# A change to a kernel

A Trainium2 kernel in Tile. Each change is traced through the code before it is run; then its result is given, and at the end why.

## The inputs

From the reference program:

~~~python
D_MODEL = 1024
BATCH = 1
SEQ = 256
DEPTH = 2
MLA_HEADS = 8
MLA_NOPE = 64
MLA_ROPE = 32
MLA_QK = MLA_NOPE + MLA_ROPE
MLA_V = 64
MLA_Q_RANK = 384
MLA_KV_RANK = 256
ROPE_BASE = 10000.0
Q_BLOCK = 128
GLA_HEADS = 4
GLA_DK = 64
GLA_DV = 128
GLA_GATE_RANK = 16
GLA_TAU = 16.0
GLA_CHUNK = 64
S5_CH = 512
S5_GROUP = 16
S5_GROUPS = S5_CH // S5_GROUP
S5_STATE = 64
S5_DT_MIN = 0.001
S5_DT_MAX = 0.1
N_BRANCH = 3
BRANCH_W = 512
D_FF = 4 * D_MODEL
EPS = 1e-6
IN_SIZES = (MLA_Q_RANK, MLA_KV_RANK, MLA_ROPE,
            GLA_HEADS * GLA_DK, GLA_HEADS * GLA_DK, GLA_HEADS * GLA_DV, GLA_GATE_RANK, GLA_HEADS * GLA_DV,
            S5_CH,
            N_BRANCH * D_MODEL)
D_IN = sum(IN_SIZES)
DEPTH_2 = 1
HEAD_DIM = 64
HEADS_PER_GROUP = 8
DILATED_GROUPS = ((128, 1), (512, 4), (2048, 16))
N_GROUPS = len(DILATED_GROUPS)
N_ATTN_HEADS = N_GROUPS * HEADS_PER_GROUP
ATTN_W = N_ATTN_HEADS * HEAD_DIM
ATTN_OUT_W = HEADS_PER_GROUP * HEAD_DIM
BLOCK = 128
RMS_EPS = 1e-6
def setup_inputs(seed=0):
    out = dict(first_inputs(seed))
    for name, value in second_inputs(seed + 1).items():
        if name != "x":
            out[name + "_2"] = value
    return out
def setup_inputs(seed=0):
    import zlib
    import numpy as np
    out = dict(_drawn_inputs(seed))
    spreads = {}
    factors = {'mla_q_norm_g': 8.0,
     'mla_kv_norm_g': 8.0,
     'mla_q_head_g': 8.0,
     'mla_k_head_g': 8.0,
     'gla_b_gate': 2.752,
     'gla_out_g': 5.876,
     's5_lam_re': 64.0,
     's5_b_re': 3.423,
     's5_b_im': 3.375,
     's5_c_re': 3.444,
     's5_c_im': 3.448,
     's5_b_glu': 48.772,
     'gate_b': 8.0,
     'rel_bias_table_2': 8.005,
     'b_glu_2': 18.075,
     'b_dw_2': 9.731,
     'b_conv_ln_2': 18.719,
     'b_conv_out_2': 12.407,
     'g_post_ffn_2': 8.524,
     'g_pre_mix_2': 6.216,
     'g_conv_ln_2': 6.663,
     'g_post_mix_2': 7.252}
    for name, (base, spread) in spreads.items():
        noise = np.random.default_rng([zlib.crc32(name.encode()), seed]).standard_normal(out[name].shape)
        drawn = base * np.exp(spread * noise) if base else spread * noise
        out[name] = __import__('jax').numpy.asarray(drawn.astype(out[name].dtype))
    for name, factor in factors.items():
        out[name] = (out[name] * factor).astype(out[name].dtype)
    return out
~~~

## The kernel

This version passes the check below. Parts that the changes do not touch are left out, as marked.

~~~python
import math
from contextlib import ExitStack
import numpy as np
import concourse.bass as bass
import concourse.tile as tile
from concourse import mybir
from concourse._compat import with_exitstack
F32 = mybir.dt.float32
F32R = mybir.dt.float32r
U32 = mybir.dt.uint32
AF = mybir.ActivationFunctionType
OP = mybir.AluOpType
AX = mybir.AxisListType
P = 128
S = 256
D = 1024
EPS = 1e-6
NEG = -1e30
BIG = 3.0e38
PI = math.pi
# ... lines 21 to 24 left out
TWO_PI_LO = 2.0 * math.pi - 6.28125
GELU_C = math.sqrt(2.0 / math.pi)
# ... lines 27 to 34 left out
def _pp_cols():
    cols, n = {}, 0
    for l in range(2):
        for name, w in _PP1:
            cols[name, l] = (n, n + w)
            n += w
    for name, w in _PP2:
        cols[name] = (n, n + w)
        n += w
    return cols, n
PP_COLS, PP_N = _pp_cols()
_CST = [("ident", 128), ("ones", 128), ("cmask", 256), ("gmask", 128), ("reset", 256), ("iota", 64),
        ("cos", 32), ("sin", 32)]
CST_COLS = {}
# ... lines 49 to 53 left out
def f_blocks(w, l, c0, nk, n=1):
    return [(w, l, k, c0 + P * j, c0 + P * (j + 1)) for j in range(n) for k in range(nk)]
def t_blocks(w, l, ks, c0, c1):
    return [(w, l, k, c0, c1) for k in ks]
# ... lines 58 to 61 left out
    return out
def blk_w(b):
    return b[1] if b[0] is None else b[4] - b[3]
class Plan:
# ... lines 66 to 71 stand in the diff
        self.items.append((blocks, fn))
    def do(self, fn):
        self.items.append((None, fn))
    def step(self, gen, n=1, pri=0):
# ... lines 76 to 88 left out
    def units(self):
        return [b for b, _ in self.items if b is not None]
# ... lines 91 to 104 left out
def make(k, tc, ins, out, dbg=None):
    nc = tc.nc
    plan = Plan()
    k.nc, k.tc = nc, tc
# ... lines 109 to 116 stand in the diff
    def mm_f(ps, H, L, aH, aL, nk, off=0, m=P):
        for i in range(nk):
            w = slice((off + i) * m, (off + i + 1) * m)
            nc.tensor.matmul(ps, H[:, w], aH[:, i, :], start=(i == 0), stop=False)
            nc.tensor.matmul(ps, H[:, w], aL[:, i, :], start=False, stop=False)
            nc.tensor.matmul(ps, L[:, w], aH[:, i, :], start=False, stop=(i == nk - 1))
    def mm_t(ps, aH, aL, ki, t, H, L, cols, start, stop):
# ... lines 124 to 130 stand in the diff
        o = sm(n, f"rsq{n}") if out is None else out
        nc.gpsimd.tensor_tensor(o, m, k.mhalf[:, 0:1].to_broadcast([P, n]), op=OP.pow)
        return o
    def mm_tile():
        return k.ps_mm.tile([P, 512], F32, tag="mm", name="mm")
    def acc_tile():
        return k.ps_acc.tile([P, 512], F32, tag="acc", name="acc")
    def tr_tile():
        return k.ps_tr.tile([P, 512], F32, tag="tr", name="tr")
    def t4(name="t4", shape=(P, 1024), dt=F32):
        return k.main.tile(list(shape), dt, tag="t4", name=name)
    def t2(name="t2", shape=(P, 512), dt=F32):
        return k.main.tile(list(shape), dt, tag="t2", name=name)
    def t1(name="t1", shape=(P, 256), dt=F32):
        return k.main.tile(list(shape), dt, tag="t1", name=name)
    def behind(first, second):
        tc.add_manual_dep(second.ins, first.ins.name,
                          mybir.DependencyInfo(mybir.DependencyClass.Sync, mybir.DependencyReason.DATA))
    def dump(name, ap):
        if dbg is not None and name in dbg:
            nc.sync.dma_start(dbg[name], ap)
    def dump_x(name):
        if dbg is not None and name in dbg:
            for t in range(2):
                nc.sync.dma_start(dbg[name][:, t, :], k.xt[t])
    k.__dict__.update(split=split, mm_f=mm_f, mm_t=mm_t, sm=sm, rsq=rsq, mm_tile=mm_tile,
                      behind=behind, acc_tile=acc_tile, tr_tile=tr_tile, t4=t4, t2=t2, t1=t1, dump=dump, dump_x=dump_x)
    return plan
def norm_rs(k, ss, eps=EPS * D):
    m = k.sm(1, "nm")
    k.nc.vector.tensor_scalar(m, ss[:, 0:1], ss[:, 1:2], eps, op0=OP.add, op1=OP.add)
    return k.rsq(m, 1)
def transpose_half(k, t, q, src, g, dst):
    nc = k.nc
    ts = slice(t * P, (t + 1) * P)
    ps = {"m": k.mm_tile, "a": k.acc_tile, "t": k.tr_tile}[NT[2 * t + q]]()
    for j in range(4):
        c = q * 4 + j
# ... lines 169 to 175 stand in the diff
def sumsq(k, src_half, ss, h):
    junk = k.nrm.tile([P, 512], F32, tag="junk", name="junk")
    k.nc.scalar.activation(junk, src_half, AF.Square, accum_out=ss[:, h:h + 1])
def raw_pair(k):
# ... lines 180 to 182 left out
def pair_of(h):
    return lambda c: (h[0], h[1], c)
def x_half(t, h, k):
    return k.xt[t][:, h * 512:(h + 1) * 512]
def residual_raw(k, t, accs, scale, g, dst):
    nc = k.nc
    with k.tc.high_priority(PRI_N):
        for h in range(2):
            xs = x_half(t, h, k)
            if scale is None:
# ... lines 193 to 195 left out
            transpose_half(k, t, h, k.xt[t], g, dst)
def token_ss(k, t):
    ss = k.sm(2, f"ss{t}")
    for h in range(2):
        sumsq(k, x_half(t, h, k), ss, h)
    return ss
def norm_full(k, t, rsn, ss, gb, dst):
    nc = k.nc
    rs = norm_rs(k, ss)
    nc.vector.tensor_scalar(rsn[:, t:t + 1], rs, math.sqrt(D), None, op0=OP.mult)
    xn = k.nrm.tile([P, D], F32, tag="xn", name="xn")
    nc.vector.scalar_tensor_tensor(xn, k.xt[t], rsn[:, t:t + 1], gb, op0=OP.mult, op1=OP.mult)
    for q in range(2):
        transpose_half(k, t, q, xn, None, dst)
def row_tile(k, i, name):
    gb = k.t4(name)
    k.nc.sync.dma_start(gb, k.ins["rows"][i:i + 1, :].partition_broadcast(P))
    return gb
def post_residual(k, t, accs, gb, eps=EPS * D):
    nc = k.nc
    ss = k.sm(2, "ssp")
# ... lines 217 to 220 left out
    sumsq(k, accs[0], ss, 0)
    scaled(0)
    sumsq(k, accs[1], ss, 1)
    rs = norm_rs(k, ss, eps)
    scaled(1)
    for h in range(2):
        xs = x_half(t, h, k)
        nc.vector.scalar_tensor_tensor(xs, ag[h], rs, xs, op0=OP.mult, op1=OP.add)
        yield h, slice(h * 512, (h + 1) * 512), xs
def spill_x(k, t):
    k.nc.sync.dma_start(k.xd[t], k.xt[t])
def full_norm(k, st, row, h):
    gb = row_tile(k, row, "gnorm")
    st.rsn = k.small.tile([P, 2], F32, tag="rsn", name="rsn")
    for t in range(2):
        norm_full(k, t, st.rsn, token_ss(k, t), gb, pair_of(h))
    st.hrs = k.small.tile([P, 2], F32, tag="hrs", name="hrs")
    k.nc.vector.tensor_scalar(st.hrs, st.rsn, 0.5, None, op0=OP.mult)
def load_x(k, src):
    k.xt = []
    for t in range(2):
        x = k.t4(f"x{t}")
        k.nc.sync.dma_start(x, src[t])
        k.xt.append(x)
def new_h(k):
    hH = k.act.tile([P, 8, S], F32R, tag="hH", name="hH")
    hL = k.act.tile([P, 8, S], F32R, tag="hL", name="hL")
    return hH, hL
def s5_setup(k, l, st):
    nc = k.nc
    pp = k.pp
# ... lines 252 to 255 left out
    def raw(name, i):
# ... lines 257 to 259 left out
    st.c, st.cs = raw("s5c", 2), raw("s5cs", 3)
    b, bs = raw("s5b", 0), raw("s5bs", 1)
# ... lines 262 to 272 left out
    st.f, st.r, st.ET, st.F = f, r, {}, {}
# ... lines 274 to 308 left out
    st.EL = sp.tile([P, 2, 4, 16, 2], F32, tag="EL", name="EL")
    for c in range(2):
        nc.scalar.activation(st.EL[:, 0, :, :, c], LR, AF.Copy)
        nc.scalar.activation(st.EL[:, 1, :, :, c], LI, AF.Copy, scale=(-1.0, 1.0)[c])
    for x, c in ((st.c, 1), (st.cs, 0)):
        xv = x.rearrange("p (j c) i -> p c j i", c=2)[:, c]
        nc.scalar.activation(xv, xv, AF.Copy, scale=-1.0)
    st.b, st.bs = b, bs
# ... lines 317 to 319 left out
    nc.vector.tensor_tensor(bu, bs, bcl(kb[:, 1], 16), op=OP.mult)
    nc.vector.tensor_add(b, bt, bu)
    for c in range(2):
        nc.scalar.activation(bs.rearrange("p (j c) i -> p c j i", c=2)[:, c],
                             b.rearrange("p (j c) i -> p c j i", c=2)[:, 1 - c], AF.Copy)
    yield
def s5_powers(k, st, name, nk, x, xs, ct, op):
    nc = k.nc
    js = slice(8 * ct, 8 * ct + 8)
    def lam(c):
        return bcl4(st.EL[:, c, 0:nk].rearrange("p k j c -> p (j c) k", c=2)[:, js], 16)
    o = k.t2(name, (P, 8, nk, 16))
    t = k.t2(name + "t", (P, 8, nk, 16))
    nc.vector.tensor_tensor(o, bck(x[:, js], nk), lam(0), op=OP.mult)
    nc.vector.tensor_tensor(t, bck(xs[:, js], nk), lam(1), op=OP.mult)
    nc.vector.tensor_tensor(o, o, t, op=op)
    return o
# ... lines 337 to 368 stand in the diff
    yield
def s5_tables(k, st):
    nc = k.nc
    def v(name):
# ... lines 373 to 394 left out
    st.Sn = k.t4("Sn", (P, 16, 64))
    nc.scalar.activation(st.Sn, rm, AF.Sin, scale=-TWO_PI_DN)
    nc.scalar.activation(ph, rm, AF.Sin, scale=PI)
    nc.scalar.activation(ph, ph, AF.Square)
    nc.scalar.activation(ph, ph, AF.Copy, scale=-2.0, bias=1.0)
    st.C = ph
    nc.vector.tensor_tensor(rm, bcm(k.reset[:, 0:64], 16), bcl(r4, 64), op=OP.mult)
    st.D = rm
    yield
def s5_tile_run(k, l, st, ct, prep):
    nc = k.nc
    js = slice(4 * ct, 4 * ct + 4)
    ps = k.tr_tile()
    for q in range(4):
        for kk in range(4):
            nc.tensor.matmul(ps[32 * kk:32 * kk + 32, 64 * q:64 * q + 64], k.ident[:, 32 * q:32 * q + 32],
                             st.su[:, ct, 3 - kk, :], start=True, stop=True)
    us = k.t1("s5us", (P, 4, 64))
    nc.scalar.activation(us.rearrange("p a b -> p (a b)"), ps[:, :S], AF.Copy)
    ps = k.acc_tile()
    for q in range(4):
        E = st.ET[2 * ct + q // 2][:, q % 2]
# ... lines 417 to 429 left out
    for c in range(2):
        nc.vector.tensor_tensor_scan(g[:, c], st.D[:, js].rearrange("p q n -> p (q n)"), a[:, c], 0.0,
# ... lines 432 to 440 left out
    F = st.F.pop(ct)
    if not prep:
        s5_expand(k, k.s5F[:, :, 1:5], F)
    ps = k.acc_tile()
    su = st.su[:, ct].rearrange("p s n -> p (s n)")
# ... lines 446 to 459 left out
    for ct in range(4):
# ... lines 461 to 466 left out
    st.y = k.t4("s5y", (P, 4, S))
    for ct in range(4):
# ... lines 469 to 480 left out
    st.g2 = k.t4("s5g2", (P, 4, S))
    nc.vector.scalar_tensor_tensor(st.g2, w, 1.0, y, op0=OP.add, op1=OP.mult)
    st.gH = k.t4("s5gH", (P, 4, S), F32R)
    st.gL = k.t4("s5gL", (P, 4, S), F32R)
    k.split(st.gH, st.gL, st.g2, 0.5)
    st.oH = k.t4("s5oH", (P, 4, S), F32R)
    st.oL = k.t4("s5oL", (P, 4, S), F32R)
def s5_glu_tile(k, l, st, n, H, L, off):
    nc = k.nc
    ps = k.mm_tile()
# ... lines 491 to 496 left out
def gla(k, l, st):
    nc = k.nc
    pp = k.pp
    bg = pp("bgate", l)
    ps = k.acc_tile()
# ... lines 502 to 530 left out
    ps = k.tr_tile()
    for tt in range(2):
# ... lines 533 to 537 left out
    for par in range(2):
        ps = k.acc_tile()
        psv = ps.rearrange("p (a b c) -> p a b c", a=2, b=2)
        rows = slice(64 * par, 64 * par + 64)
        for tt in range(2):
# ... lines 543 to 545 left out
        for tt in range(2):
# ... lines 547 to 568 left out
    st.goH = k.t4("goH", (P, 4, S), F32R)
    st.goL = k.t4("goL", (P, 4, S), F32R)
# ... lines 571 to 574 left out
    for par in range(2):
        rows = slice(64 * par, 64 * par + 64)
        todo = [(tt, T, half) for tt in range(2) for T in range(2) for half in range(2)]
        for tt, T, half in todo:
# ... lines 579 to 582 left out
        for tt, T, half in todo:
# ... lines 584 to 588 left out
    for tt in range(2):
        ss = k.sm(4, "gss")
# ... lines 591 to 610 left out
    ps = k.tr_tile()
# ... lines 612 to 619 left out
    st.rs = k.small.tile([P, 4], F32, tag="mla_rs", name="mla_rs")
    k.rsq(m, 4, st.rs)
    st.rs2 = k.small.tile([P, 4], F32, tag="mla_rs2", name="mla_rs2")
# ... lines 623 to 625 left out
    ps = k.tr_tile()
# ... lines 627 to 630 left out
    st.ssk = k.sm(2, "ssk")
# ... lines 632 to 634 left out
    st.kr = k.small.tile([P, 2, 32], F32, tag="kr", name="kr", bufs=1)
# ... lines 636 to 644 left out
    st.gA, st.gB = [], []
# ... lines 646 to 657 left out
def mla_q_evac(k, l, st, t, ps):
# ... lines 659 to 662 left out
    ss = k.sm(4, "qss")
    nc.vector.tensor_reduce(ss, sq, axis=AX.X, op=OP.add)
    nc.vector.tensor_scalar(ss, ss, st.rs2[:, t:t + 1], 1.0 / 96, op0=OP.mult, op1=OP.mult)
    nc.vector.tensor_scalar(ss, ss, EPS, None, op0=OP.add)
# ... lines 667 to 671 left out
    rb = k.small.tile([P, 4, 32], F32, tag="ropeb", name="ropeb")
# ... lines 673 to 678 left out
def mla_kv_evac(k, l, st, t, ps, v):
# ... lines 680 to 683 left out
    ss = k.sm(4, "kss")
    nc.vector.tensor_reduce(ss, sq, axis=AX.X, op=OP.add)
# ... lines 686 to 693 left out
    nc.scalar.activation(v, psv[:, :, 64:128], AF.Copy, scale=st.rs[:, 2 + t:3 + t])
    return kn
def mla_attn(k, l, st, hf):
    nc = k.nc
    scale = 96.0 ** -0.5
    for pr in range(2):
        qk = []
        for src, g in ((st.qn[hf], "qhg"), (st.kn[hf], "khg")):
            ps = k.tr_tile()
            for hh in range(2):
                for t in range(2):
                    nc.tensor.transpose(ps[0:96, (2 * hh + t) * P:(2 * hh + t + 1) * P],
                                        src[t][:, 2 * pr + hh, :], k.ident)
            dst = k.t2("mla_T", (P, 2, S))
            nc.scalar.activation(dst[0:96].rearrange("p a b -> p (a b)"), ps[0:96], AF.Copy,
                                 scale=k.pp(g, l)[0:96, :])
            qk.append(dst)
        yield
        qT, kT = qk
        po = k.acc_tile()
        pb = []
        for hh in range(2):
            ps = k.acc_tile()
# ... lines 717 to 735 left out
        for hh in range(2):
            pt = k.tr_tile()
            for b in range(3):
                nc.tensor.transpose(pt[:, b * P:(b + 1) * P], pb[hh][:, b * P:(b + 1) * P], k.ident)
            pTs.append(k.t2("mla_pT"))
            last = nc.scalar.activation(pTs[hh][:, 0:384], pt[:, 0:384], AF.Copy)
        yield
        for j, (o, cs) in enumerate((((slice(0, S)), slice(0, S)), (slice(P, S), slice(S, 3 * P)))):
            for hh in range(2):
                k.behind(last, nc.tensor.matmul(po[64 * hh:64 * hh + 64, o], st.v[:, j, 4 * hf + 2 * pr + hh, :],
                                                pTs[hh][:, cs], start=(j == 0), stop=(j == 1)))
        yield
        k.split(st.moH[:, 2 * hf + pr], st.moL[:, 2 * hf + pr], po[:, 0:S])
        yield
class TAcc:
    def __init__(self, k, n, hold=None):
        self.k, self.n, self.hold = k, n, HOLD if hold is None else hold
        self.accs = [[k.acc_tile() for _ in range(2)] for _ in range(2)]
        self.held = []
    def mm(self, u, t, aH, aL, ki, H, L, hs=(0, 1)):
        for h in hs:
            self.k.mm_t(self.accs[t][h], aH, aL, ki, t, H, L, slice(h * 512, (h + 1) * 512),
                        u == 0, u == self.n - 1)
    def unit(self, u, aH, aL, ki, H, L):
        self.mm(u, 0, aH, aL, ki, H, L)
        if u < self.n - self.hold:
            self.mm(u, 1, aH, aL, ki, H, L)
        else:
            self.held.append((u, 1, aH, aL, ki, H, L))
    def finish(self):
        for h in range(2):
# ... lines 767 to 773 stand in the diff
        def run(H, L):
            if u == 0:
                box["ps"] = [k.acc_tile(), k.acc_tile()]
            for j in range(2):
                aH, aL, i = src()(2 * u + j)
                k.mm_t(box["ps"][0], aH, aL, i, 0, H, L, slice(512 * j, 512 * j + 512),
                       u == 0 and j == 0, u == 3 and j == 1)
            held.append((u, H, L))
            if u == 3:
                evac(0, box["ps"][0])
                for uu, HH, LL in held:
                    for j in range(2):
                        aH, aL, i = src()(2 * uu + j)
                        k.mm_t(box["ps"][1], aH, aL, i, 1, HH, LL, slice(512 * j, 512 * j + 512),
                               uu == 0 and j == 0, uu == 3 and j == 1)
                evac(1, box["ps"][1])
        return run
# ... lines 791 to 798 stand in the diff
        H, L = k.t4("fH4", (P, 4, S), F32R), k.t4("fL4", (P, 4, S), F32R)
        for n in range(4):
            hid[n] = (H[:, n:n + 1], L[:, n:n + 1])
        hid["4"] = H, L
    H, L = hid["4"]
    ts = slice(t * P, (t + 1) * P)
    ps = k.tr_tile()
# ... lines 806 to 811 stand in the diff
        k.mm_f(ps[:, :S], H, L, st.hH, st.hL, nk)
        with k.tc.high_priority(PRI_E):
            evac(ps)
    plan.unit(blocks, run)
def plan_layer(k, plan, l, st, st_next, row_next):
    nc = k.nc
    def gv_evac(t, ps):
        if t == 0:
            st.gv = k.t4("gv", (P, 2, 512))
        nc.scalar.activation(st.gv[:, t], ps, AF.Copy, scale=st.rsn[:, t:t + 1])
# ... lines 822 to 828 stand in the diff
        th = k.t2("grth")
        nc.scalar.activation(th, ps, AF.Tanh, scale=st.hrs[:, t:t + 1])
        nc.vector.scalar_tensor_tensor(st.sr[:, t], th, 1.0, ps, op0=OP.add, op1=OP.mult)
    t_cols(k, plan, st, "gr", "w_in", l, C_GR, gr_evac, lambda: st.raw, gains)
    def su_evac(n):
        def run(ps):
            if n == 0:
                st.su = k.t4("su", (P, 4, 4, 64))
            nc.scalar.activation(st.su[:, n], ps[:, :S].rearrange("p (n s) -> p s n", s=4), AF.Copy)
        return run
    def kg_evac(ps):
        st.kg = k.t1("kg")
        nc.scalar.activation(st.kg[0:64], ps[0:64, :S], AF.Copy)
    def gqk_evac(name, n, scale):
        def run(ps):
            if n == 0:
                setattr(st, name, k.t2(name, (P, 2, S)))
            nc.scalar.activation(getattr(st, name)[:, n], ps[:, :S], AF.Copy, scale=scale)
        return run
    def lat_evac(name, gname, n):
        def run(ps):
            H = k.main.tile([P, 1, S], F32R, tag="lat", name=name + "H")
            L = k.main.tile([P, 1, S], F32R, tag="lat", name=name + "L")
            k.split(H[:, 0], L[:, 0], ps[:, :S], k.pp(gname, l)[:, n:n + 1])
# ... lines 853 to 858 left out
    st.gt = {}
    st.cqH, st.cqL, st.cqsq, st.ckvH, st.ckvL, st.ckvsq = {}, {}, {}, {}, {}, {}
    def gate_evac(b, n):
        def evac(ps):
# ... lines 863 to 865 left out
            nc.scalar.activation(st.gt[b, n // 2][:, n % 2], ps[:, :S], AF.Tanh, scale=0.5,
                                 bias=k.pp("gateb", l)[:, i:i + 1])
        return evac
    st.mrg = {}
    st.mH, st.mL = {}, {}
    order = []
    def br(b, n2):
        w, src = (("w_br_mla", "mo"), ("w_br_gla", "go"), ("w_br_s5", "o"))[b]
# ... lines 874 to 876 left out
        def run(H, L):
            aH, aL = getattr(st, src + "H"), getattr(st, src + "L")
            ps = k.mm_tile()
            for j in range(2):
                k.mm_f(ps[:, j * S:(j + 1) * S], H, L, aH, aL, 4, 4 * j)
# ... lines 882 to 889 left out
            if mode == 2:
                mH = k.t2("mH", (P, 2, S), F32R)
                mL = k.t2("mL", (P, 2, S), F32R)
                k.split(mH, mL, m, 0.5)
# ... lines 894 to 927 left out
    st.qn, st.kn = {}, {}
    fns = {"glu": glu, "uq": uq, "ukv": ukv}
    def cols(name, c0, evac):
# ... lines 931 to 958 left out
    box = {}
# ... lines 960 to 973 left out
    def norm2():
# ... lines 975 to 980 left out
        st.hH, st.hL = h
        st.r2 = k.small.tile([P, 2], F32, tag="r2", name="r2")
        for t in range(2):
            ss = token_ss(k, t)
# ... lines 985 to 1000 left out
    def ff1(n):
        def evac(ps):
# ... lines 1003 to 1005 left out
            hH = k.t1("fH", (P, 1, S), F32R)
            hL = k.t1("fL", (P, 1, S), F32R)
# ... lines 1008 to 1010 left out
    def ff2(n):
        def run(H, L):
            if n == 0:
                box["f"] = TAcc(k, 32)
            hH, hL = hid.pop(n)
# ... lines 1016 to 1021 left out
    nxt = 0
# ... lines 1023 to 1037 left out
        nx.raw = raw_pair(k)
# ... lines 1039 to 1044 left out
        nx.hH, nx.hL = h
# ... lines 1046 to 1048 left out
    st.hb = k.small.tile([P, 4], F32, tag="hb", name="hb")
# ... lines 1050 to 1057 left out
    st.cv = k.main.tile([P, 8, S], F32, tag="cv", name="cv")
# ... lines 1059 to 1087 left out
def tok_bcast(k, v):
    nc = k.nc
    ps = k.acc_tile()
    for t in range(2):
        dg = k.small.tile([P, P], F32, tag="diag", name="diag", bufs=1)
        nc.vector.tensor_scalar(dg, k.ident, v[:, t:t + 1], None, op0=OP.mult)
        nc.tensor.matmul(ps[:, t * P:(t + 1) * P], k.ones, dg, start=True, stop=True)
    return ps
# ... lines 1096 to 1101 left out
    ps = k.tr_tile()
# ... lines 1103 to 1108 left out
def conv_ln(k, st):
    nc = k.nc
    cv = [st.cv[:, 4 * i:4 * i + 4] for i in range(2)]
    ps = chan_sum(k, cv, True)
# ... lines 1113 to 1120 left out
    ps = chan_sum(k, sq, False)
# ... lines 1122 to 1125 left out
    rb = tok_bcast(k, rs)[:, :S]
    yield
    st.cH = [k.t4("cH", (P, 4, S), F32R) for _ in range(2)]
    st.cL = [k.t4("cL", (P, 4, S), F32R) for _ in range(2)]
    for h, c in enumerate(cv):
        nc.vector.tensor_tensor(c, c, bcm(rb, 4), op=OP.mult)
# ... lines 1132 to 1145 left out
    ps = k.tr_tile()
# ... lines 1147 to 1152 left out
def attn2(k, st, sp):
# ... lines 1154 to 1156 left out
    rows = [slice(64 * i, 64 * i + 64) for i in hs]
# ... lines 1158 to 1167 left out
        ps = [k.acc_tile() for _ in hs]
# ... lines 1169 to 1190 left out
    for g in range(3):
        pT = []
        for i in hs:
# ... lines 1194 to 1197 left out
            last = nc.scalar.activation(pT[i][:, 0:384].rearrange("p (b c) -> p b c", b=3)[:, :, ::-1],
# ... lines 1199 to 1209 left out
def plan_second(k, plan, st):
    nc = k.nc
    Q0, K0, V0, A0, G0, ZA, ZC = 0, 1536, 3072, 4608, 5632, 6656, 7680
    st.v2, st.q, st.k, st.u = {}, {}, {}, {}
    def gains(u):
        return [k.pp("gpre")[:, i:i + 1] for i in (2 * u, 2 * u + 1)]
    def v_cols(g):
        def evac(t, ps):
# ... lines 1218 to 1227 left out
    def glu_a(i):
        def evac(ps):
# ... lines 1230 to 1232 left out
    def glu_gate(i):
        def evac(ps):
# ... lines 1235 to 1241 left out
    def qk_unit(nm, c0, tl, key, scale):
        def evac(ps):
# ... lines 1244 to 1247 left out
            nc.scalar.activation(o, ps[:, :S].rearrange("p (t c) -> p t c", t=2) if nm == "q" else ps[:, :S],
                                 AF.Copy, scale=scale)
            (st.q if nm == "q" else st.k)[key] = d
        f_unit(k, plan, st, f_blocks("w_in_2", 0, c0 + tl * P, 8), evac)
    def z_unit(d, c0, n):
        def evac(ps):
# ... lines 1254 to 1256 left out
        f_unit(k, plan, st, f_blocks("w_in_2", 0, c0 + n * P, 8), evac)
    za, zc, mm, m1, box = {}, {}, {}, {}, {}
    def merge(n2):
# ... lines 1260 to 1263 left out
        k.split(mH, mL, a, 0.5)
# ... lines 1265 to 1278 left out
    def conv_out(n):
        def run(H, L):
# ... lines 1281 to 1288 left out
            nc.scalar.activation(x, ps[:, :S], AF.Identity, bias=k.pp("bconv")[:, n:n + 1])
# ... lines 1290 to 1296 left out
    def mix(n):
        def run(H, L):
            if n == 0:
                box["a"] = TAcc(k, 8)
                load_x(k, k.xd)
            mH, mL = mm.pop(n)
            box["a"].unit(n, mH, mL, 0, H, L)
        plan.unit(t_blocks("w_mix_out_2", 0, (n,), 0, D), run)
    def heads():
        st.aoH = k.t4("aoH", (P, 4, S), F32R)
        st.aoL = k.t4("aoL", (P, 4, S), F32R)
# ... lines 1308 to 1314 left out
    for tok in SCHED2.split():
# ... lines 1316 to 1319 left out
            plan.drain(*chains[tok[1:]])
        else:
            fns[name](int(n))
    def norm2():
# ... lines 1324 to 1350 stand in the diff
            nc.vector.tensor_mul(s, ps[:, :S], st.rsB)
            nc.scalar.activation(s, s, AF.Silu)
            sg[i] = s
        f_unit(k, plan, st, f_blocks("w_ffn_in_2", 0, i * P, 8), evac)
    def ffu(i):
        def evac(ps):
            s = sg.pop(i)
            nc.vector.tensor_tensor(s, ps[:, :S], s, op=OP.mult)
            hH = k.t1("fH", (P, 1, S), F32R)
            hL = k.t1("fL", (P, 1, S), F32R)
            k.split(hH[:, 0], hL[:, 0], s)
            hid[i] = (hH, hL)
        f_unit(k, plan, st, f_blocks("w_ffn_in_2", 0, FFN_H + i * P, 8), evac)
    def ffo(i):
        def run(H, L):
            if i == 0:
                box["f"] = TAcc(k, 22)
            hH, hL = hid.pop(i)
            box["f"].unit(i, hH, hL, 0, H, L)
        plan.unit(t_blocks("w_ffn_out_2", 0, (i,), 0, D), run)
    def g4_evac(t, ps):
        sg["4", t] = k.t2("ffs4")
        nc.scalar.activation(sg["4", t], ps, AF.Silu, scale=st.rsn[:, t:t + 1])
    def u4_evac(t, ps):
        s = sg.pop(("4", t))
# ... lines 1376 to 1382 stand in the diff
        ffu(i)
        for _ in range(2 if i < 7 else 1):
            ffo(nxt)
            nxt += 1
    ffo(21)
    def fin():
        a = box["f"]
        gb = row_tile(k, 1, "gpost")
        nc.vector.tensor_scalar(gb, gb, math.sqrt(D), None, op0=OP.mult)
        for t in range(2):
            if t:
                a.finish()
            with k.tc.high_priority(PRI_M):
                for _, cs, xs in post_residual(k, t, a.accs[t], gb, st.eps2[:, t:t + 1]):
                    nc.sync.dma_start(k.out[t * P:(t + 1) * P, cs], xs)
    plan.do(fin)
AHEAD = 3
PRI_W = 1
PRI_E = 1
# ... lines 1402 to 1409 stand in the diff
    "g2_3 g2_4 a !s g2_0 g2_1 a a a a a g2_6 a a a glu0 a uq1 glu1 a g2_7 b2_0 g2_5 b2_1 ukv1 b b g0_6 b b b g0_0 "
    "b2_2 b b g0_1 g0_4 g0_2 b2_3 b g0_3 !a b !b g0_7 g0_5",
    "kg gk0 gq0 su0 su1 su3 su2 s s cq0 gq1 s l gk1 s s l s cq1 s cq2 s l l s g2_0 ckv0 l ckv1 l s s s g2_1 t l t "
    "s g2_2 g2_3 l uq0 ukv0 l l a !s glu0 a !l a g2_4 a glu1 a g2_7 a g2_5 g2_6 a b2_0 b2_1 b2_2 uq1 a b2_3 ukv1 "
# ... lines 1414 to 1427 left out
def build_plan(k, tc, ins, out, dbg=None):
    plan = make(k, tc, ins, out, dbg)
    k.ins, k.out = ins, out
    sts = [K(), K(), K()]
    plan.do(lambda: first(k, sts[0]))
    plan_layer(k, plan, 0, sts[0], sts[1], 3)
    plan_layer(k, plan, 1, sts[1], sts[2], 4)
    plan_second(k, plan, sts[2])
# ... lines 1436 to 1457 stand in the diff
    nc.sync.dma_start(k.cst[:, P:], k.ins["cst"][:, P:])
    nc.sync.dma_start(k.wg, k.ins["wg"])
    h = new_h(k)
    full_norm(k, st, 2, h)
    st.hH, st.hL = h
    for name, l in (("outg", 0), ("outg", 1), ("gateb", 0), ("gateb", 1), ("bglug", None), ("wdw", None)):
        nc.vector.tensor_scalar(k.pp(name, l), k.pp(name, l), 0.5, None, op0=OP.mult)
_SMALL_INS = ["x", "cst", "pp", "wg", "s5p", "oneh", "rtab", "rows"]
@with_exitstack
def tile_kernel(ctx: ExitStack, tc: tile.TileContext, wst, x, cst, pp, wg, s5p, oneh, rtab, rows, out, dbg=None):
    nc = tc.nc
    k = K()
    ins = dict(x=x, cst=cst, pp=pp, wg=wg, s5p=s5p, oneh=oneh, rtab=rtab, rows=rows)
    plan = build_plan(k, tc, ins, out, dbg)
    pool = lambda name, bufs=1, **kw: ctx.enter_context(tc.tile_pool(name=name, bufs=bufs, **kw))
    PS = bass.MemoryType.PSUM
    const = pool("const")
    k.small = pool("small", 2)
    k.s5p = pool("s5p")
    k.act = pool("act")
    wraw = pool("wraw", 3)
    whl = pool("whl", 4)
# ... lines 1480 to 1482 left out
    k.tr_y = k.acc_tile
    k.dram = pool("dr", 1, space=bass.MemoryType.DRAM)
    k.xd = k.dram.tile([2, P, D], F32, tag="xd", name="xd")
    k.cst = const.tile([P, CST_N], F32, name="cst")
    k.ppt = const.tile([P, PP_N], F32, name="ppt")
# ... lines 1488 to 1491 left out
    def ppf(name, l=None):
        a, b = PP_COLS[name] if l is None else PP_COLS[name, l]
        return k.ppt[:, a:b]
    k.pp = ppf
    mstack = ctx.enter_context(ExitStack())
    lay = mstack.enter_context(tc.tile_pool(name="lay", bufs=1, reuse_waits="tile"))
# ... lines 1498 to 1500 left out
    k.s5F = lay.tile([P, 8, 5, 32], F32, name="s5F")
# ... lines 1502 to 1505 left out
        def tile(self, shape, dt, tag, name):
            return self.pool.tile(shape, dt, tag=tag, name=name, bufs=self.bufs[tag])
# ... lines 1508 to 1513 left out
        def tile(self, shape, dt, tag, name):
            if tag == "xn":
                return k.t4(name)
            return k.t2(name)
    k.nrm = Nrm()
    units = plan.units()
    offs, o = [], 0
    for b in units:
# ... lines 1522 to 1554 stand in the diff
def _rel_bucket(d):
    f = np.float32
    df = np.maximum(d, 1).astype(f)
    large = 16 + (np.log(df / f(16)) / f(math.log(2048 / 16)) * f(16)).astype(np.int32)
    return np.where(d < 16, d, np.minimum(large, 31))
def _constants():
    f = np.float32
    c = np.zeros((P, CST_N), f)
    def put(name, a):
        lo, hi = CST_COLS[name]
        c[:, lo:hi] = a
    i = np.arange(P)
    put("ident", np.eye(P, dtype=f))
# ... lines 1568 to 1586 left out
def _pack(inp):
    f = np.float32
    A = {n: np.asarray(v) for n, v in inp.items()}
    def cols(v):
        return v.reshape(-1, P).T
    pp = np.zeros((P, PP_N), f)
    def put(key, a):
        lo, hi = PP_COLS[key]
        pp[:a.shape[0], lo:hi] = a
    for l in range(2):
        for nm, src in (("n1g", "norm1_g"), ("n2g", "norm2_g"), ("gateb", "gate_b"), ("qg", "mla_q_norm_g"),
                        ("kvg", "mla_kv_norm_g"), ("bgate", "gla_b_gate"), ("bglu", "s5_b_glu"),
                        ("outg", "gla_out_g")):
            put((nm, l), cols(A[src][l]))
        put(("d", l), cols(A["s5_d"][l].reshape(-1)))
        for nm, src in (("qhg", "mla_q_head_g"), ("khg", "mla_k_head_g")):
            v = np.ones((96, 1), f)
            v[:64, 0] = A[src][l][:64]
            put((nm, l), v)
        for nm, src in (("qrow", "mla_q_head_g"), ("krow", "mla_k_head_g")):
            put((nm, l), np.broadcast_to(A[src][l][64:96], (P, 32)))
        for nm, src in (("lre", "s5_lam_re"), ("lim", "s5_lam_im")):
            put((nm, l), A[src][l].reshape(16, P).T)
        put(("ldt", l), np.repeat(A["s5_log_dt"][l].reshape(16, 2).T, 64, axis=0))
    for nm, src in (("gpre", "g_pre_mix_2"), ("gffn", "g_pre_ffn_2"), ("bdw", "b_dw_2"), ("gln", "g_conv_ln_2"),
                    ("bln", "b_conv_ln_2"), ("bconv", "b_conv_out_2")):
        put(nm, cols(A[src][0]))
    put("bglua", cols(A["b_glu_2"][0][:D]))
    put("bglug", cols(A["b_glu_2"][0][D:]))
# ... lines 1616 to 1624 left out
    return {
        "x": A["x"].reshape(S, D),
        "cst": cst,
        "pp": pp,
# ... lines 1629 to 1639 left out
def _stream(inp):
    A = {n: np.asarray(v) for n, v in inp.items()}
    parts = []
    for blocks in _unit_order():
        row = []
        for b in blocks:
            if b[0] is None:
                row.append(np.zeros((P, b[1]), np.float32))
            else:
                w, l, r, c0, c1 = b
# ... lines 1650 to 1670 left out
~~~

## The check

Each version is built for the chip and then run in the instruction-level simulator with its race detector on. The run must end, and the outputs must be finite and agree with the reference within bounds. A version can fail by a data race, a semaphore race, a deadlock, NaN or inf, wrong values, a read of memory that it has not written, or a refusal by the build. The simulator fills memory that was never written with NaN and refuses most reads of bytes that still belong to an earlier tile. Tile gives a tile its slot at its first write; tiles of one tag take their slots in the order in which the code first writes them, while other ready work may be reordered; a deadlock over slots is found when the kernel is built.

## Change 1, to the kernel above

~~~diff
--- before.py
+++ after.py
@@ -66,6 +66,7 @@
     def __init__(self):
         self.items = []
         self.scales = {}
+        self.late = set()
     def unit(self, blocks, fn, scale=None):
         if scale is not None:
             self.scales[len(self.units())] = scale
@@ -109,8 +110,9 @@
     plan.tc = tc
     def split(H, L, src, scale=None):
         if scale is None:
-            nc.scalar.activation(H, src, AF.Copy)
+            i = nc.scalar.activation(H, src, AF.Copy)
             nc.vector.tensor_sub(L, src, H)
+            return i
         else:
             nc.scalar.activation(H, src, AF.Copy, scale=scale)
             nc.vector.scalar_tensor_tensor(L, src, scale, H.bitcast(F32), op0=OP.mult, op1=OP.subtract)
@@ -124,7 +126,7 @@
         tt = slice(t * P, (t + 1) * P)
         nc.tensor.matmul(ps, aH[:, ki, tt], H[:, cols], start=start, stop=False)
         nc.tensor.matmul(ps, aH[:, ki, tt], L[:, cols], start=False, stop=False)
-        nc.tensor.matmul(ps, aL[:, ki, tt], H[:, cols], start=False, stop=stop)
+        k.last_mm = nc.tensor.matmul(ps, aL[:, ki, tt], H[:, cols], start=False, stop=stop)
     def sm(n, name="sm"):
         return k.small.tile([P, n], F32, tag=name, name=name)
     def rsq(m, n, out=None):
@@ -169,7 +171,7 @@
         nc.tensor.transpose(ps[:, j * P:(j + 1) * P], src[:, c * P:(c + 1) * P], k.ident)
     H, L, i = dst(4 * q)
     if g is None:
-        k.split(H[:, i:i + 4, ts], L[:, i:i + 4, ts], ps.rearrange("p (c n) -> p c n", c=4))
+        return k.split(H[:, i:i + 4, ts], L[:, i:i + 4, ts], ps.rearrange("p (c n) -> p c n", c=4))
     else:
         for j in range(4):
             k.split(H[:, i + j, ts], L[:, i + j, ts], ps[:, j * P:(j + 1) * P], g[:, 4 * q + j:4 * q + j + 1])
@@ -337,32 +339,36 @@
 def s5_expand(k, dst, src):
     for g in range(2):
         rows, cols = slice(64 * g, 64 * g + 64), slice(16 * g, 16 * g + 16)
-        k.nc.scalar.activation(dst[rows, :, :, cols], src[rows], AF.Copy)
+        last = k.nc.scalar.activation(dst[rows, :, :, cols], src[rows], AF.Copy)
+    return last
 def s5_tile_prep(k, st, ct):
     nc = k.nc
     js = slice(8 * ct, 8 * ct + 8)
     ep = k.s5ep
     s5_expand(k, ep[:, :, 0:1], st.b[:, js].unsqueeze(2))
-    s5_expand(k, ep[:, :, 1:4], s5_powers(k, st, "s5e", 3, st.b, st.bs, ct, OP.add))
+    made = s5_expand(k, ep[:, :, 1:4], s5_powers(k, st, "s5e", 3, st.b, st.bs, ct, OP.add))
     epq = ep.rearrange("p (q c) s i -> p q c (s i)", c=2)
+    pts = [k.tr_tile(), k.acc_tile()]
     for hq in range(2):
-        ps = k.tr_tile()
         for qq in range(2):
             for c in range(2):
-                nc.tensor.transpose(ps[:, (2 * qq + c) * P:(2 * qq + c + 1) * P], epq[:, 2 * hq + qq, c], k.ident)
+                k.behind(made, nc.tensor.transpose(pts[hq][:, (2 * qq + c) * P:(2 * qq + c + 1) * P],
+                                                   epq[:, 2 * hq + qq, c], k.ident))
+    for hq in range(2):
+        ps = pts[hq]
         E = k.main.tile([P, 2, 2, P], F32, tag="gt", name="ET")
         nc.scalar.activation(E.rearrange("p a b c -> p (a b c)"), ps, AF.Copy)
         st.ET[2 * ct + hq] = E
     yield
     st.F[ct] = s5_powers(k, st, "s5f", 4, st.c, st.cs, ct, OP.subtract)
     s5_expand(k, k.s5F[:, :, 0:1], st.c[:, js].unsqueeze(2))
-    s5_expand(k, k.s5F[:, :, 1:5], st.F[ct])
+    made = s5_expand(k, k.s5F[:, :, 1:5], st.F[ct])
     Fq = k.s5F.rearrange("p (q c) s i -> p q c (s i)", c=2)
     ps = k.tr_tile()
     for c in range(2):
         for q in range(4):
-            nc.tensor.matmul(ps[32 * q:32 * q + 32, 0:128], epq[:, q, c, 0:32], Fq[:, q, c, 0:128],
-                             start=(c == 0), stop=(c == 1))
+            k.behind(made, nc.tensor.matmul(ps[32 * q:32 * q + 32, 0:128], epq[:, q, c, 0:32],
+                                            Fq[:, q, c, 0:128], start=(c == 0), stop=(c == 1)))
     for q in range(4):
         r32 = slice(32 * q, 32 * q + 32)
         nc.scalar.activation(k.W[r32, ct, :, r32], ps[r32, 0:128].rearrange("p (a b) -> p a b", a=4), AF.Copy)
@@ -767,7 +773,7 @@
             for a in self.held:
                 self.mm(*a, hs=(h,))
         self.held = []
-def t_cols(k, plan, st, name, w, l, c0, evac, src, gains=None, after=None):
+def t_cols(k, plan, st, name, w, l, c0, evac, src, gains=None, after={}):
     held = []
     box = {}
     def fn(u):
@@ -791,8 +797,8 @@
     for u in range(4):
         plan.unit(t_blocks(w, l, (2 * u, 2 * u + 1), c0, c0 + 512), fn(u),
                   None if gains is None else lambda u=u: gains(u))
-        if u == 0 and after is not None:
-            plan.do(after)
+        if u in after:
+            plan.do(after[u])
 def hid4(k, hid, t, r):
     nc = k.nc
     if t == 0:
@@ -806,6 +812,9 @@
     for n in range(4):
         nc.tensor.transpose(ps[:, n * P:(n + 1) * P], r[:, n * P:(n + 1) * P], k.ident)
     k.split(H[:, :, ts], L[:, :, ts], ps.rearrange("p (c n) -> p c n", c=4))
+def behind_last(k, fn):
+    with k.tc.issue_after(k.last_mm.ins):
+        fn()
 def f_unit(k, plan, st, blocks, evac, nk=8):
     def run(H, L):
         ps = k.mm_tile()
@@ -822,7 +831,7 @@
     def gains(u):
         return [k.pp("n1g", l)[:, i:i + 1] for i in (2 * u, 2 * u + 1)]
     t_cols(k, plan, st, "gv", "w_in", l, C_GV, gv_evac, lambda: st.raw, gains,
-           (lambda: second(k, st)) if l == 0 else None)
+           {AT1: lambda: behind_last(k, lambda: first_t(k, st, 1)), 2: lambda: second(k, st)} if l == 0 else {})
     def gr_evac(t, ps):
         if t == 0:
             st.sr = k.t4("sr", (P, 2, 512))
@@ -1324,27 +1333,33 @@
         a = box["a"]
         gb = row_tile(k, 0, "gpost")
         nc.vector.tensor_scalar(gb, gb, math.sqrt(D), None, op0=OP.mult)
-        h = new_h(k)
-        for t in range(2):
-            if t:
-                a.finish()
+        st.hH, st.hL = h = new_h(k)
+        st.rsn = k.small.tile([P, 2], F32, tag="rsn", name="rsn")
+        st.eps2 = k.small.tile([P, 2], F32, tag="eps2", name="eps2")
+        def tile_chain(t):
             with k.tc.high_priority(PRI_M):
                 for q, _, _ in post_residual(k, t, a.accs[t], gb):
                     transpose_half(k, t, q, k.xt[t], k.pp("gffn"), pair_of(h))
-        st.hH, st.hL = h
-        st.rsn = rsn = k.small.tile([P, 2], F32, tag="rsn", name="rsn")
-        st.eps2 = k.small.tile([P, 2], F32, tag="eps2", name="eps2")
-        for t in range(2):
+        def tile_stats(t):
             ss = token_ss(k, t)
-            nc.vector.tensor_scalar(rsn[:, t:t + 1], norm_rs(k, ss), math.sqrt(D), None, op0=OP.mult)
+            nc.vector.tensor_scalar(st.rsn[:, t:t + 1], norm_rs(k, ss), math.sqrt(D), None, op0=OP.mult)
             nc.vector.tensor_scalar(ss[:, 0:1], ss[:, 0:1], ss[:, 1:2], EPS * D, op0=OP.add, op1=OP.add)
             nc.vector.tensor_scalar(st.eps2[:, t:t + 1], ss[:, 0:1], EPS, None, op0=OP.mult)
-        rb = tok_bcast(k, rsn)
+        box["chain"], box["stats"] = tile_chain, tile_stats
+        tile_chain(0)
+        a.finish()
+    def norm2_second():
+        box["chain"](1)
+        box["stats"](0)
+    def norm2_rows():
+        rb = tok_bcast(k, st.rsn)
         st.rsB = k.t1("rsB")
         nc.scalar.activation(st.rsB, rb[:, :S], AF.Copy)
         k.dump_x("xm")
     plan.do(norm2)
     hid, sg = {}, {}
+    n0 = len(plan.units())
+    plan.late |= {n0 + 1, n0 + 2, n0 + 3}
     def ffg(i):
         def evac(ps):
             s = k.t1("ffs")
@@ -1376,7 +1391,9 @@
         nc.vector.tensor_tensor(s, ps, s, op=OP.mult)
         hid4(k, hid, t, s)
     for c0, evac in ((0, g4_evac), (FFN_H, u4_evac)):
-        t_cols(k, plan, st, "ff", "w_ffn_in_2", 0, c0, evac, lambda: pair_of((st.hH, st.hL)))
+        t_cols(k, plan, st, "ff", "w_ffn_in_2", 0, c0, evac, lambda: pair_of((st.hH, st.hL)),
+               after={} if c0 else {AT: lambda: behind_last(k, norm2_second), 2: lambda: box["stats"](1)})
+    plan.do(norm2_rows)
     nxt = 0
     for i in range(4, 22):
         ffg(i)
@@ -1402,8 +1419,10 @@
 CV = (0, 0, 1, 1)
 CONV_A = (3, 7, 11, 15, 19, 23, 27)
 NT = "mtmt"
+AT1 = 2
 PRI_N = 30
 PRI_M = 30
+AT = 1
 SCHED = (
     "su0 kg s s s su2 s su1 su3 gk0 s gq0 s gq1 s s cq0 gk1 l s cq2 s l s ckv0 l g1_1 ckv1 l s l s l l s cq1 s l "
     "s g1_2 g1_0 t s g1_4 t s l l l g1_6 g1_3 s s g1_7 !l g1_5 b1_0 s s b1_1 s b1_2 s s uq0 s b1_3 g2_2 ukv0 s "
@@ -1436,22 +1455,30 @@
     return plan
 def first(k, st):
     nc = k.nc
+    warm = k.t2("warm")
+    nc.vector.memset(warm, 0.0)
     k.xt = [k.t4(f"x{t}") for t in range(2)]
     nc.sync.dma_start(k.ident, k.ins["cst"][:, 0:P])
-    for t in range(2):
-        for h in range(2):
-            nc.sync.dma_start(x_half(t, h, k), k.ins["x"][t * P:(t + 1) * P, h * 512:(h + 1) * 512])
-        if t == 0:
-            nc.sync.dma_start(k.ppt[:, 0:8], k.ins["pp"][:, 0:8])
+    nc.sync.dma_start(x_half(0, 0, k), k.ins["x"][0:P, 0:512])
+    nc.scalar.dma_start(k.ppt[:, 0:8], k.ins["pp"][:, 0:8])
+    nc.scalar.dma_start(x_half(0, 1, k), k.ins["x"][0:P, 512:1024])
+    k.load(3)
+    for h in range(2):
+        nc.sync.dma_start(x_half(1, h, k), k.ins["x"][P:S, h * 512:(h + 1) * 512])
     nc.vector.memset(k.mhalf, -0.5)
     nc.gpsimd.memset(k.am, 0.0)
     nc.gpsimd.memset(k.W, 0.0)
     nc.gpsimd.memset(k.s5ep, 0.0)
     nc.gpsimd.memset(k.s5F, 0.0)
     st.raw = raw_pair(k)
-    for t in range(2):
-        for q in range(2):
-            transpose_half(k, t, q, k.xt[t], None, st.raw)
+    for n in (384, 384, 256):
+        ps = k.acc_tile()
+        nc.tensor.matmul(ps[:, 0:n], warm[:, 0:P], warm[:, 0:n], start=True, stop=True)
+    firsts = first_t(k, st, 0)
+    with k.tc.issue_after(firsts[0].ins):
+        k.divide(3)
+def first_t(k, st, t):
+    return [transpose_half(k, t, q, k.xt[t], None, st.raw) for q in range(2)]
 def second(k, st):
     nc = k.nc
     nc.sync.dma_start(k.ppt[:, 8:], k.ins["pp"][:, 8:])
@@ -1522,33 +1549,42 @@
         offs.append(o)
         o += P * sum(blk_w(x) for x in b)
     ready = {}
-    def fetch(i):
-        with tc.high_priority(PRI_W):
-            fetch_(i)
-    def fetch_(i):
-        n = sum(blk_w(x) for x in units[i])
-        raw = wraw.tile([P, 1024], F32, tag="raw", name="raw")
-        nc.sync.dma_start(raw[:, :n], bass.AP(tensor=wst.tensor, offset=wst.offset + offs[i], ap=[[n, P], [1, n]]))
-        H = whl.tile([P, 1024], F32R, tag="wH", name="wH")
-        L = whl.tile([P, 1024], F32R, tag="wL", name="wL")
-        if i in plan.scales:
-            lo = 0
-            for b, sc in zip(units[i], plan.scales[i]()):
-                hi = lo + blk_w(b)
-                k.split(H[:, lo:hi], L[:, lo:hi], raw[:, lo:hi], sc)
-                lo = hi
-        else:
-            k.split(H[:, :n], L[:, :n], raw[:, :n])
-        ready[i] = (H, L)
+    raws = {}
+    def load(n):
+        for i in range(len(raws), min(n, len(units))):
+            with tc.high_priority(PRI_W):
+                w = sum(blk_w(x) for x in units[i])
+                raws[i] = wraw.tile([P, 1024], F32, tag="raw", name="raw")
+                nc.sync.dma_start(raws[i][:, :w],
+                                  bass.AP(tensor=wst.tensor, offset=wst.offset + offs[i], ap=[[w, P], [1, w]]))
+    def divide(n):
+        for i in range(k.divided, min(n, len(units))):
+            with tc.high_priority(PRI_W):
+                w = sum(blk_w(x) for x in units[i])
+                H = whl.tile([P, 1024], F32R, tag="wH", name="wH")
+                L = whl.tile([P, 1024], F32R, tag="wL", name="wL")
+                if i in plan.scales:
+                    lo = 0
+                    for b, sc in zip(units[i], plan.scales[i]()):
+                        hi = lo + blk_w(b)
+                        k.split(H[:, lo:hi], L[:, lo:hi], raws[i][:, lo:hi], sc)
+                        lo = hi
+                else:
+                    k.split(H[:, :w], L[:, :w], raws[i][:, :w])
+                ready[i] = (H, L)
+            k.divided = i + 1
+    k.load, k.divide, k.divided = load, divide, 0
     done = 0
-    nxt = 0
     for blocks, fn in plan.items:
         if blocks is None:
             fn()
             continue
-        while nxt <= min(done + AHEAD, len(units) - 1):
-            fetch(nxt)
-            nxt += 1
+        for i in range(done + AHEAD + 1):
+            load(i + 1)
+            if i not in plan.late or i <= done:
+                divide(i + 1)
+            else:
+                break
         H, L = ready.pop(done)
         done += 1
         fn(H, L)
~~~

### Trace

**Step 1. The hunks in order.**
- `Plan` gains `self.late`, a set of unit indices.
- `split` returns its ScalarE copy when there is no scale. `mm_t` stores the last matmul in `k.last_mm`. `transpose_half` returns the copy when `g is None`.
- `s5_expand` returns its last activation. `s5_tile_prep` takes one tr tile and one acc tile before its transposes, and adds `behind(made, ...)` edges.
- `t_cols` takes a dict `after={}`, keyed by unit number, in place of one callable run after unit 0. `behind_last` wraps a callable in `issue_after`.
- The gv call passes a dict with the keys `AT1` and `2`.
- `norm2` is split into `norm2`, `norm2_second` and `norm2_rows`. `plan.late` gets three units.
- Constants `AT1 = 2` and `AT = 1` are added.
- `first` gains a `warm` tile, dummy matmuls, DMAs on two queues, `k.load(3)` and `k.divide(3)`. It transposes token tile 0 only, and `first_t` is new.
- `fetch` is split into `load` and `divide`.

**Step 2. The fetch loop.** Does each unit have its `ready` entry when popped? In `first`, `k.load(3)` fills `raws[0..2]`, three tiles in `wraw` (3 buffers), and `k.divide(3)` makes `ready[0..2]` in `whl` (4 buffers), so `k.divided` is 3. At `done = 0` the loop runs i = 0..3: `load(4)` adds raw 3, which reuses the slot of raw 0, whose divide is already in the code. `divide(4)` makes `ready[3]`. A middle trip with `done = n0-2` covers i up to n0+1: unit n0 is already divided, then n0+1 is loaded and, being late, ends the loop. At `done = n0+1`, `i <= done` lets it be divided before `ready.pop(done)`. At the tail, `min(n, len(units))` bounds both functions. Every popped unit exists.

**Step 3. Scales read early.** `k.divide(3)` calls `plan.scales[i]()` for the first units if, as the printed order suggests, they are the gv units; these read `n1g` columns of `k.ppt`. The columns `k.ppt[:, 0:8]` are written by `nc.scalar.dma_start(k.ppt[:, 0:8], ...)`, traced before `k.divide(3)`. Moving `second` behind unit 2 means units up to 5 are divided before the rest of `ppt` is loaded; units 4 and 5 are gr units, whose gains are the same eight columns. The loaded columns suffice.

**Step 4. The s5 hunks.** The acc tile holds 512 fp32, one bank, and four transposes of 128 columns fill it exactly. Each tile is read by its own `nc.scalar.activation(..., ps, AF.Copy)`, and `ep`'s writers precede the transposes in the code. `behind` adds a wait from the last expansion to TensorE, in program direction. No cycle appears. The acc buffer count is on omitted lines.

**Step 5. The opening and who writes `st.raw`.** Before the change, `first` ran

`for t in range(2): for q in range(2): transpose_half(k, t, q, k.xt[t], None, st.raw)`

so both token halves of `raw` were written. Now `first` calls only `first_t(k, st, 0)`. With `t = 0`, `ts = slice(0, 128)`, so the splits write `H[:, i:i+4, 0:128]` and `L[:, i:i+4, 0:128]`. Columns 128..255 are left to `first_t(k, st, 1)`. Where is that call? The only printed one is in the dict

`{AT1: lambda: behind_last(k, lambda: first_t(k, st, 1)), 2: lambda: second(k, st)}`

Is it reached?

**Step 6. Evaluating that dict.** The constants hunk sets `AT1 = 2`. The display is therefore `{2: A, 2: B}`. Python keeps the later value for an equal key, so the dict has a single entry, `{2: second}`. In `t_cols`, `if u in after: plan.do(after[u])` gives:
- u = 0: nothing.
- u = 1: nothing.
- u = 2: `second`.
- u = 3: nothing.

`first_t(k, st, 1)` is never put in the plan. Does `second` do that work? It loads constants, makes a new `h` and calls `full_norm(k, st, 2, h)`, whose transposes go to `pair_of(h)`, that is `hH` and `hL`. It does not write `st.raw`. The closure is lost with no error when the plan is built.

**Step 7. The read of the missing half.** The gv call uses `lambda: st.raw` as its source. In `run` at u = 3, after `evac(0, ...)`, the loop over `held` calls `k.mm_t(box["ps"][1], aH, aL, i, 1, HH, LL, ...)`. In it `tt = slice(128, 256)`, and the stationary operands are `aH[:, ki, 128:256]` and `aL[:, ki, 128:256]`. The first such trip (uu = 0, j = 0) already reads bytes that no instruction wrote. The last (uu = 3, j = 1) does the same for its chunk. The gr units read the same half afterwards. `raw_pair`'s body is left out, but its tiles are requested here, before any normalisation, and the printed writers of layer 0's pair cover token tile 0 only. No later call fills the gap before u = 3: `residual_raw` and `raw_pair` for the next layer come at that layer's boundary.

**Step 8. What those bytes hold.** The kernel is at its start, and the bytes of the pair's second half have no earlier writer among the printed lines. The simulator fills such bytes with NaN, so the matmul consumes unwritten memory, and a NaN would follow into `gv` if the run went on.

**Step 9. Second-block hunk, for the same key fault.** There the dict is `{AT: ..., 2: ...}` with `AT = 1`, so the keys differ. `norm2_second` runs after unit 1 and `stats(1)` after unit 2. `g4_evac` reads `st.rsn[:, 0:1]` and `[:, 1:2]` at u = 3, after both writes. `hH` half 1 is written by `chain(1)` after unit 1 and first read at u = 3. `box["ps"]` takes two acc tiles at unit n0 while `accs[1]` is live; `chain(0)` has traced the reads of `accs[0]` by then. `u4_evac` and `ffg` come later, and `rsB` is set by `norm2_rows` before `ffg`. This part closes.

**Step 10. The warm tile.** `nc.vector.memset(warm, 0.0)` covers all 512 columns, and the dummy matmuls read at most 384 of them. They write acc tiles that nobody reads, each with `start=True`. No NaN comes from there.

**Step 11. Weighing.** The duplicate key 2 in the gv dict drops `first_t(k, st, 1)` on every schedule. The first consequence is the gv matmuls of token tile 1 reading a half of `st.raw` that was never written. NaN in the values is the downstream form of the same fault. The forecast is failure by a read of unwritten memory.

Verdict before the run: it reads memory that it has not written, or goes out of bounds (chance of passing: 3 in 100).

### Result

The version read memory that it had not written, or went out of bounds.

~~~text
RuntimeError: Attempt to read data for sbuf tensor rH_120 (id: 20) accessed memory that's uninitialized
~~~

## Trying a fix

Step 6 found this fault: `AT1 = 2` duplicates the key 2, dropping `first_t(k, st, 1)`. `rH_120` is likely the high half of `st.raw`, from the left-out `raw_pair`. A repair needs a distinct key before unit 3; `AT1 = 1` supplies it. `AT = 1` already differs.

~~~diff
--- before.py
+++ after.py
@@ -1420,5 +1420,5 @@
 CONV_A = (3, 7, 11, 15, 19, 23, 27)
 NT = "mtmt"
-AT1 = 2
+AT1 = 1
 PRI_N = 30
 PRI_M = 30
~~~

With keys 1 and 2, `first_t(k, st, 1)` enters the plan after unit 1 and `second` after unit 2, so both halves of `st.raw` are written before unit 3 reads the second. New risk: two more PSUM tiles, from `mm_tile` and `tr_tile`, and ordering edges behind unit 1's last matmul, while the `whl` slots are held until unit 3. Those edges point backwards, so a deadlock is unlikely. A hidden later fault remains possible. Chance of passing: 87 in 100.

The patched version passed the check.

The run confirms that distinct keys are enough: with `AT1 = 1` the check passes, and the second half of `st.raw` gets its writer before unit 3 (not run on a chip). This cures the fault and gives up only the later place that `AT1 = 2` asked for. The dicts still break if `AT1` or `AT` is set to 2; chaining both callables at one key, in the order written, would mend that (not run). No run tested the other hunks alone.

## Why change 1 failed

The rule has two parts: as the message shows, the simulator refuses a plain matmul's SBUF read of bytes that nothing wrote, and a Python dict display keeps only the later value of two equal keys. Before the change, the `for t in range(2)` loop in `first` wrote both token halves of `st.raw` unconditionally, so no key decided whether a writer existed.

A chip would compute wrong values too (not run): the code gives those matmuls whatever SBUF held, so `gv` for token tile 1 would be wrong.

The trace in hindsight. Step 6 decided it by evaluating the dict, and step 7 followed the loss to the matmuls that read columns 128:256.

Step 3 rests on the left-out column order of `_PP1` for `n1g`, step 4 on the left-out acc buffer count, and steps 7 and 8 on the unseen `raw_pair`. The patched version settles the missing writer. It also keeps the late units of step 2, the s5 edges of step 4, the split `norm2` of step 9 and the opening of steps 3 and 10, and ran clean in the simulator with all of them together.

To carry over. When work is moved into a dict of callbacks keyed by named constants, substitute the constants and check that the keys differ, then confirm that each moved writer still runs before the first read of its bytes.
